# A change to a kernel

A Trainium2 kernel in raw Bass. Each change is traced through the code before it is run; then its result is given, and at the end why.

## The inputs

From the reference program:

~~~python
D_MODEL = 1024
BATCH = 1
SEQ = 256
DEPTH = 2
D_FF = 2816
CHUNK = 128
A_GROUPS = 8
A_GROUP_DIM = 128
A_WIDTH = A_GROUPS * A_GROUP_DIM
B_HEAD_DIM = 64
B_WIDTH = D_MODEL
B_HEADS = B_WIDTH // B_HEAD_DIM
DECAY_LORA = 64
AAA_LORA = 64
MV_LORA = 32
GATE_WIDTH = 2 * D_MODEL
SHIFT_WIDTH_FIRST = 3 * B_WIDTH + DECAY_LORA + AAA_LORA
SHIFT_WIDTH_REST = SHIFT_WIDTH_FIRST + MV_LORA
IN_WIDTH_FIRST = GATE_WIDTH + 2 * A_WIDTH + SHIFT_WIDTH_FIRST
IN_WIDTH_REST = GATE_WIDTH + 2 * A_WIDTH + SHIFT_WIDTH_REST
NORM_EPS = 1e-6
LN_EPS = 1e-5
GN_EPS = 64e-5
_first_inputs = first_inputs
_narrow_inputs = first_inputs
N_MIXERS = 2
HEAD_DIM = 64
FOX_HEADS = D_MODEL // HEAD_DIM
DIL_HEADS = D_MODEL // HEAD_DIM
DIL_CONFIGS = ((128, 1), (512, 4), (2048, 16))
N_DIL_GROUPS = len(DIL_CONFIGS)
ROPE_THETA = 500000.0
ROPE_DIM = HEAD_DIM // 4
Q_BLOCK = 128
EPS = 1e-6
MACARON_WEIGHT = 0.5
N_SUBLAYERS = 3
N_FOX_LAYERS = (DEPTH + 1) // 2
N_DIL_LAYERS = DEPTH // 2
def setup_inputs(seed=0):
    out = dict(first_inputs(seed))
    for name, value in second_inputs(seed + 1).items():
        if name != "x":
            out[name + "_2"] = value
    return out
def setup_inputs(seed=0):
    import zlib
    import numpy as np
    out = dict(_drawn_inputs(seed))
    spreads = {}
    factors = {'mod_b_2': 8.0,
     'norm_g_2': 8.0,
     'fox_b_f_2': 2.909,
     'fox_q_g_2': 8.0,
     'fox_k_g_2': 8.0,
     'dil_q_g_2': 8.0,
     'dil_k_g_2': 8.0}
    for name, (base, spread) in spreads.items():
        noise = np.random.default_rng([zlib.crc32(name.encode()), seed]).standard_normal(out[name].shape)
        drawn = base * np.exp(spread * noise) if base else spread * noise
        out[name] = __import__('jax').numpy.asarray(drawn.astype(out[name].dtype))
    for name, factor in factors.items():
        out[name] = (out[name] * factor).astype(out[name].dtype)
    return out
~~~

## The kernel

This version passes the check below. Parts that the changes do not touch are left out, as marked.

~~~python
import numpy as np
import concourse.bass as bass
from concourse import mybir
F32 = mybir.dt.float32
F32R = mybir.dt.float32r
I32 = mybir.dt.int32
I8 = mybir.dt.int8
ALU = mybir.AluOpType
ACT = mybir.ActivationFunctionType
AX = mybir.AxisListType
P = 128
T = 256
# ... lines 13 to 18 left out
CH = 128
NCH = T // CH
# ... lines 21 to 23 left out
FFN_UNITS = FT + DOWN_UNITS
NORM_EPS = 1e-6
LN_EPS = 1e-5
GN_EPS = 64e-5
DECAY_SCALE = float(np.exp(-0.5))
# ... lines 29 to 34 stand in the diff
AHEAD = 3
COL = {}
_at = 0
for _l in range(2):
    for _name, _n in (("ffn1_norm", 8), ("mix_norm", 8), ("ffn2_norm", 8), ("ln_g", 8), ("ln_b", 8),
                      ("mu", 26), ("a0", 8), ("v0", 8), ("k_k", 8), ("k_a", 8), ("r_k", 8),
                      ("gn_g", 8), ("gn_b", 8)):
        COL[_name, _l] = _at
        _at += _n
for _name, _n in (("final_norm", 8), ("norm_g", 48), ("c", 8), ("fox_g", 2), ("dil_g", 6), ("inv_freq", 1)):
    COL[_name] = _at
    _at += _n
# ... lines 47 to 53 stand in the diff
FIRST_HALF = ("score0", "score1", "score2", "score3", "low", "z0", "p0", "t0", "z1", "p1", "t1", "z2", "p2", "t2")
SECOND_HALF = ("z3", "p3", "t3", "z4", "p4", "t4", "z5", "p5", "rhs0", "u0", "st", "rhs1", "u1", "y")
CUM_STEP = 11
MOD_FFN = 6
# ... lines 58 to 64 left out
GROUP_STEPS = {0: "mean", 1: "square", 3: "var", 5: "invert0", 6: "invert1", 7: "root", 8: "scale", 9: "affine",
# ... lines 66 to 79 left out
        self.emptied = {"act": 0, "dve": 0}
# ... lines 81 to 86 left out
    def use(self, key, engine, at_once=True):
        self.uses[key] = (len(self.order), engine)
        self.order.append(key)
        if at_once:
            self.fill(key)
            self.empty(key)
    def empty(self, key):
        engine = self.uses[key][1]
# ... lines 95 to 110 left out
def make_plan():
# ... lines 112 to 124 left out
    for l in range(2):
# ... lines 126 to 152 left out
        for c, i, a, b in SOLVE:
# ... lines 154 to 159 left out
                p.use(("mod", MOD_AT["solve", l, c, MOD_STAGES.index(a)]), "dve")
            if a == "st":
                p.use(("y", l, c), "act", at_once=False)
            if a == "y":
                p.fill(("y", l, c))
                p.empty(("y", l, c))
            if b == "score0":
                p.use(("kbt", l, c + 1), "act")
# ... lines 168 to 174 stand in the diff
            if b and i == GATE_STEPS[0]:
                p.use(("gate", l, c + 1), "act", at_once=False)
            if b and i == GATE_STEPS[-1]:
                p.fill(("gate", l, c + 1))
# ... lines 179 to 244 left out
def build_program(nc, src, out):
    sem = {}
    def signal(name):
        sem[name] = nc.alloc_semaphore(name)
        return sem[name]
    at = [nc.sbuf_base + (-nc.sbuf_base) % 64]
    def place(name, shape, dt=F32, where=None):
        size = int(np.prod(shape[1:])) * (1 if dt == I8 else 4)
        size += -size % 32
        if where is None:
            where = at[0]
            at[0] += size
        return nc.alloc_sbuf_tensor_at(name, list(shape), dt, offset=where)
    raw = place("raw_units", [P, RAW_SLOTS, TPU * P])
    split = place("split_halves", [P, SPLIT_SLOTS, 2, HALF * P], F32R)
    x = place("x", [P, DT, T])
    h = place("h_split", [P, 2, DT, T], F32R)
    pieces_at = at[0]
# ... lines 263 to 269 stand in the diff
    gain2 = place("modulated_gain", [P, 6, DT])
    gate2 = place("residual_gate", [P, 6, DT])
    one_less_ka = place("one_less_ka", [P, 2, DT])
    rstd = place("rstd", [P, T])
    state_scale = nc.alloc_sbuf_tensor_at("state_scale", [P, 2], F32, offset=pieces_at + 2112)
    arena = at[0] + (-at[0]) % 32
    KB = 1024
# ... lines 277 to 283 stand in the diff
    k_ = over("k", [P, DT, T], 8)
    v_ = over("v", [P, DT, T], 16)
    decay = over("decay", [P, NCH, D], 24)
    a_ = over("a", [P, DT, T], 32)
# ... lines 288 to 301 left out
    e_pos = nc.alloc_sbuf_tensor_at("exp_pos", [P, NCH, CH + 1], F32, offset=pieces_at)
    e_neg = nc.alloc_sbuf_tensor_at("exp_neg", [P, NCH, CH + 1], F32, offset=pieces_at + 1056)
    gbk = (over("scores_0", [P, 4, 4 * CH], 64), over("scores_1", [P, 4, 4 * CH], 72))
    t_inv = over("inverse", [P, 2, 4, CH], 80)
# ... lines 306 to 325 stand in the diff
    logits = (over("logits_0", [P, GROUPS, 3 * P], 76.5), over("logits_1", [P, GROUPS, 3 * P], 87.5))
    pt = (over("probs_t_0", [P, GROUPS, 3 * P], 81), over("probs_t_1", [P, GROUPS, 3 * P], 92))
    cos = over("cos", [P, T], 85.5)
    sin = over("sin", [P, T], 86.5)
# ... lines 330 to 334 left out
    ls = over("log_sigmoid", [P, NCH, HEADS], 99)
    ls_t = over("log_sigmoid_t", [P, NCH, HEADS], 99.125)
    bf_b = over("b_f_rows", [P, HEADS], 99.25)
    ls_b = over("log_sigmoid_b", [P, NCH, P], 99.5)
# ... lines 339 to 343 left out
    lin = nc.alloc_psum_tensor("linear_banks", [P, 3, 512], F32)
    sv = nc.alloc_psum_tensor("solve_banks", [P, 5, 512], F32)
    def c_(name):
        a, n = CONST[name]
        return const[:, a:a + n]
    ident, mean_w, head_w, tri, mask = (c_(n) for n in ("ident", "mean", "head", "tri", "mask"))
# ... lines 350 to 352 left out
    def wide(ap, n, dim=1):
        return ap.unsqueeze(dim).to_broadcast([P, n, ap.shape[-1]])
# ... lines 355 to 362 left out
    lin_filled = signal("lin_filled")
    emptied = {"act": signal("emptied_by_act"), "dve": signal("emptied_by_dve")}
# ... lines 365 to 389 left out
    ya_temp = signal("ya_temp")
    ya_hi_ready = signal("ya_hi_ready")
    ya_ready = signal("ya_ready")
    scaled = signal("scaled")
# ... lines 394 to 399 stand in the diff
    z_ready = [signal(f"z_ready_{b}") for b in range(2)]
    p_done = [signal(f"p_done_{b}") for b in range(2)]
    turned = [signal(f"turned_{b}") for b in range(2)]
    rec_pe = signal("recurrence_products")
# ... lines 404 to 499 left out
    def wait_filled(eng, key):
        eng.wait_ge(lin_filled, PLAN.filled[key])
        return lin[:, PLAN.uses[key][0] % 3, :]
    def wait_emptied(eng, key):
        _, engine, count = PLAN.uses[key]
        eng.wait_ge(emptied[engine], count)
# ... lines 506 to 530 left out
    with nc.Block() as block:
        @block.sync
        def _(sp):
# ... lines 534 to 564 left out
            sp.dma_start(level_floats[:], src["level_masks"]).then_inc(masks_loaded, 16)
# ... lines 566 to 584 left out
        def _(pool):
            pool.wait_ge(masks_loaded, 16)
            nc.gpsimd.tensor_copy(level_masks[:], level_floats[:]).then_inc(masks_ready, 1)
# ... lines 588 to 592 left out
        def _(act):
            steps = [0]
            next_half = [0]
            def link(ins):
                steps[0] += 1
                ins.then_inc(act_step, 1)
                act.wait_ge(act_step, steps[0])
            def keep_ahead(w, ahead=AHEAD):
                while next_half[0] <= min(w + ahead, HALVES - 1):
# ... lines 602 to 606 left out
                    nc.scalar.activation(split[:, n % SPLIT_SLOTS, 0, :],
                                         raw[:, item % RAW_SLOTS, (n % 2) * HALF * P:(n % 2 + 1) * HALF * P],
                                         ACT.Copy).then_inc(hi_ready, 1)
# ... lines 610 to 620 left out
            def norm(n):
# ... lines 622 to 624 left out
                nc.scalar.activation(rstd[:], norm_bank, ACT.Sqrt, bias=c_("norm_eps")).then_inc(root_ready, 1)
# ... lines 626 to 663 left out
            def hidden_high(i, j):
                n = FT * i + j
                wait_emptied(act, ("gu", i, j))
                nc.scalar.activation(hidden[:, 0, j, :], product[:, n % 3, :], ACT.Copy).then_inc(hidden_hi, 1)
            def rwkv(l):
                base = MIX_AT[l]
                norm(3 * l + 1)
                for s in range(13):
# ... lines 672 to 676 left out
                    nc.scalar.activation(raw_shift[:, n % 2, :, 1:T + 1], pairs(bank), ACT.Copy)\
                        .then_inc(emptied["act"], 1)
# ... lines 679 to 682 left out
                for s in range(4):
                    wait_emptied(act, ("z", l, s))
                    part = decay[:, s // 2, (s % 2) * 512:(s % 2 + 1) * 512]
                    nc.scalar.activation(part, part, ACT.Sigmoid).then_inc(decay_ready, 1)
                for s in range(4):
# ... lines 688 to 691 left out
                    ins.then_inc(emptied["act"], 1)
                if l:
                    for s in range(4):
# ... lines 695 to 700 left out
                        ins.then_inc(emptied["act"], 1)
                for s in range(4):
                    keep_ahead(base + 2 * (13 + s) + 1)
                    bank = wait_filled(act, ("va", l, s))
                    nc.scalar.activation(va[:, 2 * s:2 * s + 2, :], pairs(bank), ACT.Gelu_apprx_tanh)\
                        .then_inc(emptied["act"], 1)
# ... lines 707 to 709 left out
                for s in range(4):
# ... lines 711 to 715 left out
                    if s == 3:
                        act.wait_ge(piece_used, PIECE_USED["vvar", l])
                        act.wait_ge(va_centred, 4 * l + 4)
                        nc.scalar.activation(rstd[:], norm_bank, ACT.Sqrt, bias=c_("ln_eps")).then_inc(root_ready, 1)
                    bank = wait_filled(act, ("u", l, s))
                    nc.scalar.activation(u_[:, 2 * s:2 * s + 2, :], pairs(bank), ACT.Gelu_apprx_tanh)\
                        .then_inc(emptied["act"], 1)
                for s in range(4):
                    root(bonus[:, 2 * s:2 * s + 2, :], bonus[:, 2 * s:2 * s + 2, :])
                for s in range(4):
                    bank = wait_filled(act, ("vat", l, s))
                    nc.scalar.activation(va[:, 2 * s:2 * s + 2, :], pairs(bank), ACT.Copy)\
                        .then_inc(emptied["act"], 1)
# ... lines 729 to 733 left out
                for s in range(4):
                    bank = wait_filled(act, ("vt", l, s))
                    nc.scalar.activation(v_[:, 2 * s:2 * s + 2, :], pairs(bank), ACT.Copy)\
                        .then_inc(emptied["act"], 1)
                gates = base + 2 * 21
                solve("cum", l, 0)
                for c, i, a, b in SOLVE:
                    if b and i == GATE_TAKEN:
                        bank = wait_filled(act, ("gate", l, c + 1))
                        act.wait_ge(scaled, DT * l + c + 2)
                        nc.scalar.activation(gate_sig[:, :, c + 1, :], pairs(bank), ACT.Sigmoid)\
                            .then_inc(emptied["act"], 1)
# ... lines 746 to 763 left out
                if l == 0:
                    for s in range(4):
                        bank = wait_filled(act, ("vback", l, s))
                        nc.scalar.activation(v_first[:, 2 * s:2 * s + 2, :], pairs(bank), ACT.Copy)\
                            .then_inc(emptied["act"], 1)
# ... lines 769 to 778 left out
            def group_norm(stage, l, s):
                w = slice(2 * s, 2 * s + 2)
# ... lines 781 to 783 left out
                elif stage == "root":
                    root(k_[:, w, :], k_[:, w, :])
                elif stage == "high":
                    act.wait_ge(yb_temp, 4 * l + s + 1)
                    nc.scalar.activation(yb_hi[:, w, :], r_[:, w, :], ACT.Copy).then_inc(yb_hi_ready, 1)
            def solve(stage, l, c):
                q, b = DT * l + c, c % 2
                n = q // 2
                four = lambda i: sv[:, 2 * b + i, :].rearrange("p (a t) -> p a t", a=4)
                if stage == "cum":
                    bank = wait_filled(act, ("cum", l, c))
                    cum = bank[:, 0:NCH * (CH + 1)].rearrange("p (j t) -> p j t", j=NCH)
                    if q:
                        act.wait_ge(scaled, q)
                    nc.scalar.activation(e_pos[:], cum, ACT.Exp)
                    nc.scalar.activation(e_neg[:], cum, ACT.Exp, scale=-1.0).then_inc(emptied["act"], 1)
                elif stage == "score0":
# ... lines 801 to 809 stand in the diff
                elif stage == "y":
                    bank = wait_filled(act, ("y", l, c))
                    nc.scalar.activation(r_[:, c, :], bank[:, 0:T], ACT.Copy).then_inc(emptied["act"], 1)
            def attention(l):
# ... lines 814 to 822 left out
                def qk_root(g, c):
                    bank = wait_filled(act, ("ss", l, g, c))
                    nc.scalar.activation(ssr[:, (DT * g + c) % 2, :, :], pairs(bank), ACT.Sqrt, scale=1.0 / HD,
                                         bias=c_("norm_eps")).then_inc(emptied["act"], 1)
                for g in range(ng):
                    for c in range(DT):
# ... lines 829 to 839 left out
                        ins.then_inc(emptied["act"], 1)
                        if c:
                            qk_root(g, c - 1)
                        if c % 2:
# ... lines 844 to 847 left out
                            nc.scalar.activation(vtok[:, g, :, s * 2 * P:(s + 1) * 2 * P], pairs(bank), ACT.Copy)\
                                .then_inc(emptied["act"], 1)
# ... lines 850 to 863 left out
                def high_of(c):
                    bank = wait_filled(act, ("o", l, c))
                    nc.scalar.activation(o_hi[:, c, :], bank[:, 0:T], ACT.Copy).then_inc(o_hi_ready, 1)
                exponentials(0)
                for hd in range(HEADS):
                    if hd + 1 < HEADS:
                        exponentials(hd + 1)
                    for g in range(ng):
                        m = HEADS * g + hd if l == 0 else HEADS + GROUPS * hd + g
                        act.wait_ge(pt_done, m + 1)
                        nc.scalar.activation(pt[hd % 2][:, g, :], sv[:, 3 + m % 2, 0:3 * P], ACT.Copy).then_inc(pt_ready, 1)
# ... lines 875 to 896 left out
        def _(dve):
# ... lines 898 to 900 left out
            def link(ins):
                steps[0] += 1
                ins.then_inc(dve_step, 1)
                dve.wait_ge(dve_step, steps[0])
# ... lines 905 to 971 left out
            def mod_keep(m):
                bank = wait_filled(dve, ("mod", m))
                V.tensor_tensor(mod[:, 2 * m:2 * m + 2], bank[:, 0:2], mod_b[:, 2 * m:2 * m + 2], ALU.add)\
                    .then_inc(emptied["dve"], 1)
# ... lines 976 to 980 left out
            def ffn(i):
                base = FFN_AT[i]
                norm(ffn_norm(i))
                for j in range(FT):
# ... lines 985 to 990 left out
                    V.tensor_tensor(product[:, n % 3, :], silu[:, n % 3, :], bank[:, T:2 * T], ALU.mult)\
                        .then_inc(emptied["dve"], 1)
# ... lines 993 to 1007 left out
            def residual(key, c, factor, which):
                bank = pairs(wait_filled(dve, key))
                if factor is not None:
                    V.scalar_tensor_tensor(x[:, c:c + 2, :], bank, factor, x[:, c:c + 2, :], ALU.mult, ALU.add)\
                        .then_inc(emptied["dve"], 1)
                else:
                    V.scalar_tensor_tensor(x[:, c, :], bank[:, 0, :], gate2[:, which, c:c + 1], x[:, c, :],
                                           ALU.mult, ALU.add)
                    V.scalar_tensor_tensor(x[:, c + 1, :], bank[:, 1, :], gate2[:, which, c + 1:c + 2],
                                           x[:, c + 1, :], ALU.mult, ALU.add).then_inc(emptied["dve"], 1)
            def rwkv(l):
# ... lines 1019 to 1042 left out
                for s in range(4):
                    bank = wait_filled(dve, ("z", l, s))
                    V.tensor_tensor(decay[:, s // 2, (s % 2) * 512:(s % 2 + 1) * 512], bank,
                                    w0_b[:, (s % 2) * 512:(s % 2 + 1) * 512], ALU.add).then_inc(emptied["dve"], 1)
                if l:
                    for s in range(4):
# ... lines 1049 to 1052 left out
                        V.tensor_tensor(vs, vs, diff[:], ALU.add).then_inc(v_done, 1)
# ... lines 1054 to 1059 left out
                for s in range(4):
                    bank = wait_filled(dve, ("kk", l, s))
                    V.tensor_scalar(bonus[:, 2 * s:2 * s + 2, :], pairs(bank), 1e-24, None, ALU.max)\
                        .then_inc(emptied["dve"], 1)
                bank = wait_filled(dve, ("vmean", l))
                V.tensor_copy(rstd[:], bank[:, 0:T]).then_inc(emptied["dve"], 1)
                wait_emptied(dve, ("vmean", l))
                for s in range(4):
                    w = slice(2 * s, 2 * s + 2)
                    V.tensor_tensor(va[:, w, :], va[:, w, :], wide(rstd[:], 2), ALU.subtract).then_inc(va_centred, 1)
# ... lines 1070 to 1094 left out
                for s in range(4):
                    bank = wait_filled(dve, ("sgu", l, s))
                    w = slice(2 * s, 2 * s + 2)
                    bs = bs_b[:, 2 * s * CH:(2 * s + 2) * CH].rearrange("p (g t) -> p g t", g=2)
                    bank4 = bank.rearrange("p (g j t) -> p g j t", g=2, j=NCH)
                    d4 = diff[:].rearrange("p g (j t) -> p g j t", j=NCH)
                    for j in range(NCH):
                        ins = V.tensor_tensor(d4[:, :, j, :], bank4[:, :, j, :], bs, ALU.add)
                    ins.then_inc(emptied["dve"], 1)
# ... lines 1104 to 1109 left out
                for s in range(4):
# ... lines 1111 to 1113 left out
                    for c in (2 * s, 2 * s + 1):
                        ins = V.scalar_tensor_tensor(pair[:, s % 2, c % 2, :], r_[:, c, :], col("r_k", c, l),
                                                     k_[:, c, :], ALU.mult, ALU.mult)
                    ins.then_inc(rk_ready, 1)
# ... lines 1118 to 1126 stand in the diff
                gates = base + 2 * 21
                solve("cum", l, 0)
                for c, i, a, b in SOLVE:
                    if a:
# ... lines 1131 to 1146 left out
                group_norm("mean", l, 3)
# ... lines 1148 to 1160 left out
                for s in range(4):
# ... lines 1162 to 1164 left out
                    V.tensor_tensor(diff[:], pairs(bank), gate_sig[:, 1, w, :], ALU.mult).then_inc(emptied["dve"], 1)
                    wait_emptied(dve, ("pb", l, s))
                    V.tensor_tensor(merged[:, w, :], merged[:, w, :], diff[:], ALU.add).then_inc(merged_ready, 1)
# ... lines 1168 to 1173 left out
            def first_product(l, s):
# ... lines 1175 to 1177 left out
                V.tensor_tensor(merged[:, w, :], pairs(bank), gate_sig[:, 0, w, :], ALU.mult)\
                    .then_inc(emptied["dve"], 1)
            def group_norm(stage, l, s):
                w = slice(2 * s, 2 * s + 2)
                o = k_[:, w, :]
                if stage == "mean":
                    wait_emptied(dve, ("y", l, 2 * s + 1))
                    bank = wait_filled(dve, ("gmean", l, s))
                    V.scalar_tensor_tensor(r_[:, w, :], pairs(bank), -1.0 / HD, r_[:, w, :], ALU.mult, ALU.add)\
                        .then_inc(emptied["dve"], 1)
                elif stage == "var":
                    bank = wait_filled(dve, ("gvar", l, s))
                    V.tensor_scalar(o, pairs(bank), 1.0 / HD, GN_EPS, ALU.mult, ALU.add).then_inc(emptied["dve"], 1)
# ... lines 1191 to 1203 left out
                elif stage == "bonus":
                    V.tensor_tensor(r_[:, w, :], r_[:, w, :], bonus[:, w, :], ALU.add).then_inc(yb_temp, 1)
# ... lines 1206 to 1209 left out
            def keys_of(l, s):
                o = bonus[:, 2 * s:2 * s + 2, :]
                V.reciprocal(o, o).then_inc(var_ready, 1)
                for c in (2 * s, 2 * s + 1):
                    link(V.tensor_scalar(diff[:, c % 2, :], a_[:, c, :], col("k_a", c, l),
                                         one_less_ka[:, l, c:c + 1], ALU.mult, ALU.add))
                    link(V.tensor_tensor(k_[:, c, :], k_[:, c, :], diff[:, c % 2, :], ALU.mult))
            def spatial_rest(l, s):
                w = slice(2 * s, 2 * s + 2)
# ... lines 1219 to 1221 left out
            def bonus_of(l, s):
                bank = wait_filled(dve, ("bonus", l, s))
                w = slice(2 * s, 2 * s + 2)
                V.tensor_tensor(bonus[:, w, :], pairs(bank), v_[:, w, :], ALU.mult).then_inc(emptied["dve"], 1)
            def solve(stage, l, c):
                q, b = DT * l + c, c % 2
                n = q // 2
                four = lambda i: sv[:, 2 * b + i, :].rearrange("p (a t) -> p a t", a=4)
                b4 = sv[:, 4, :]
                if stage == "cum":
                    wait_emptied(dve, ("cum", l, c))
                    if c >= 2:
                        wait_filled(dve, ("y", l, c - 2))
                    in_chunks = lambda t: t[:, c, :].rearrange("p (j t) -> p j t", j=NCH)
                    neg_incl = e_neg[:, :, 1:CH + 1]
# ... lines 1237 to 1245 stand in the diff
                        .then_inc(scaled, 1)
# ... lines 1247 to 1273 stand in the diff
                    V.tensor_copy(rh[:], b4[:, 0:P]).then_inc(rec_dve, 1)
                elif stage == "u0":
                    dve.wait_ge(rec_pe, 5 * q + 2)
                    V.tensor_scalar(nu[:], b4[:, P:2 * P], -1.0, None, ALU.mult).then_inc(rec_dve, 1)
                elif stage == "st":
                    dve.wait_ge(rec_pe, 5 * q + 3)
                    for hh in range(2):
                        w = slice(64 * hh, 64 * hh + 64)
                        ins = V.tensor_scalar(s0[w, w], b4[w, 2 * P + 64 * hh:2 * P + 64 * hh + 64],
                                              state_scale[w, b:b + 1], None, ALU.mult)
                    ins.then_inc(rec_dve, 1)
                elif stage == "rhs1":
                    dve.wait_ge(rec_pe, 5 * q + 4)
                    V.tensor_copy(rh[:], b4[:, 3 * P:4 * P]).then_inc(rec_dve, 1)
                elif stage == "u1":
                    dve.wait_ge(rec_pe, 5 * q + 5)
                    V.tensor_scalar(nu[:], b4[:, 0:P], -1.0, None, ALU.mult).then_inc(rec_dve, 1)
            def attention(l):
# ... lines 1292 to 1295 left out
                if l:
# ... lines 1297 to 1310 left out
                    V.tensor_scalar(cos[:], cos[:], -1.0, float(np.pi / 2), ALU.mult, ALU.add).then_inc(angle_ready, 1)
                    dve.wait_ge(rope_ready, 1)
                half = base
                def finish_qk(g, c):
# ... lines 1315 to 1318 left out
                    if l:
                        bank = wait_filled(dve, ("rot", l, g, c))
                        V.tensor_tensor(rot[:], pairs(bank), wide(sin[:], 2), ALU.mult).then_inc(emptied["dve"], 1)
# ... lines 1322 to 1337 left out
                if l == 0:
                    keep_ahead(half + 1)
                    bank = wait_filled(dve, ("f", 0))[:, 0:NCH * HEADS].rearrange("p (j n) -> p j n", j=NCH)
                    V.tensor_tensor(ls[:], bank, wide(bf_b[:], NCH), ALU.add).then_inc(emptied["dve"], 1)
# ... lines 1342 to 1347 left out
                def gates_of(hd):
                    V.tensor_copy(ls_b[:], ls[:, :, hd:hd + 1].to_broadcast([P, NCH, P])).then_inc(lsb_ready, 1)
# ... lines 1350 to 1364 left out
                def rest_of(c):
                    bank = wait_filled(dve, ("o", l, c))
                    dve.wait_ge(o_hi_ready, DT * l + c + 1)
                    V.tensor_tensor(o_lo[:, c, :], bank[:, 0:T], o_hi[:, c, :].bitcast(F32), ALU.subtract)\
                        .then_inc(emptied["dve"], 1)
# ... lines 1370 to 1411 left out
        def _(pe):
            M = nc.tensor.matmul
            def bank_for(key):
                n = PLAN.uses[key][0]
                if n >= 3:
                    wait_emptied(pe, PLAN.order[n - 3])
                return lin[:, n % 3, :]
# ... lines 1419 to 1425 left out
            def two_tiles(w, key, acts, ready=None):
                bank = bank_for(key)
                if ready is not None:
                    halves = [half_ready(w), half_ready(w + 1)]
                    for k in range(DT):
                        if k % 2 == 0:
                            ready(k // 2)
                        for i in range(2):
# ... lines 1434 to 1438 left out
                            if k == DT - 1:
                                ins.then_inc(halves_used if i == 0 else lin_filled, 1)
# ... lines 1441 to 1450 left out
                ins.then_inc(lin_filled, 1)
            HH = (h[:, 0, :, :], h[:, 1, :, :])
            def tokens_major(w, key, width):
# ... lines 1454 to 1469 left out
                ins.then_inc(lin_filled, 1)
# ... lines 1471 to 1486 left out
            def mod_columns(m):
# ... lines 1488 to 1491 left out
                ins.then_inc(lin_filled, 1)
            def ffn(i):
# ... lines 1494 to 1501 left out
                for d in range(4):
                    bank = bank_for(("down", i, d))
                    for e in range(2):
                        for k in range(FT):
# ... lines 1506 to 1516 left out
                            if last:
                                ins.then_inc(lin_filled, 1)
# ... lines 1519 to 1523 left out
            def transposes(key, t):
# ... lines 1525 to 1529 left out
                ins.then_inc(lin_filled, 1)
            def rwkv(l):
# ... lines 1532 to 1537 left out
                for s in range(4):
                    bank = bank_for(("z", l, s))
                    j = s // 2
                    M(bank, lora[0:64, 0, j * CH:(j + 1) * CH], w2a2[0:64, (s % 2) * 512:(s % 2 + 1) * 512],
                      start=True, stop=True).then_inc(lin_filled, 1)
                for s in range(4):
# ... lines 1544 to 1548 left out
                    ins.then_inc(lin_filled, 1)
                if l:
                    for s in range(4):
# ... lines 1552 to 1556 left out
                        ins.then_inc(lin_filled, 1)
                for s in range(4):
                    two_tiles(base + 2 * (13 + s), ("va", l, s), (HH, HH))
                for s in range(4):
# ... lines 1561 to 1563 left out
                    M(bank, head_w, pieces[:, p % 2, :, :], start=True, stop=True).then_inc(lin_filled, 1)
# ... lines 1565 to 1568 left out
                ins.then_inc(lin_filled, 1)
# ... lines 1570 to 1583 left out
                for s in range(4):
# ... lines 1585 to 1590 left out
                    ins.then_inc(lin_filled, 1)
                for s in range(4):
                    bank = bank_for(("bonus", l, s))
                    pe.wait_ge(rk_ready, 4 * l + s + 1)
                    M(bank, head_w, pair[:, s % 2, :, :], start=True, stop=True).then_inc(lin_filled, 1)
# ... lines 1596 to 1636 left out
            def gate_products(l, c, w, first, last):
# ... lines 1638 to 1646 left out
                if last == TPU:
                    ins.then_inc(lin_filled, 1)
            def group_norm(stage, l, s):
                w = slice(2 * s, 2 * s + 2)
                if stage == "mean":
                    bank = bank_for(("gmean", l, s))
                    wait_emptied(pe, ("y", l, 2 * s + 1))
                    M(bank, head_w, r_[:, w, :], start=True, stop=True).then_inc(lin_filled, 1)
                elif stage == "var":
                    bank = bank_for(("gvar", l, s))
                    pe.wait_ge(group_squared, 4 * l + s + 1)
                    M(bank, head_w, k_[:, w, :], start=True, stop=True).then_inc(lin_filled, 1)
            def solve(stage, l, c):
# ... lines 1660 to 1662 left out
                part = lambda i: slice(i * CH, (i + 1) * CH)
                lt, rbt, akt, rkt = (lambda i, a=a: gbk[b][:, i, part(a)] for a in range(4))
                v_tok = lambda j, hh: v_[:, c, j * CH + 64 * hh:j * CH + 64 * hh + 64]
                if stage == "cum":
                    bank = bank_for(("cum", l, c))
                    for j in range(NCH):
                        ins = M(bank[:, j * (CH + 1):(j + 1) * (CH + 1)], decay[:, j, c * P:(c + 1) * P], tri,
                                start=True, stop=True)
# ... lines 1671 to 1705 stand in the diff
                            ins = M(pb[:, part(i)], q_inv[:, b, i, :], z_neg[:, b, i, :], start=True, stop=True)
                        else:
                            ins = M(pb[:, part(i)], z_neg[:, b, i, :], q_inv[:, b, i, :], start=True, stop=True)
# ... lines 1709 to 1715 stand in the diff
                elif stage == "rhs0":
                    pe.wait_ge(q_final[b], n + 1)
                    for hh in range(2):
                        ins = M(b4[:, 64 * hh:64 * hh + 64], akt(2 * hh), v_tok(0, hh), start=True, stop=True)
                    ins.then_inc(rec_pe, 1)
                elif stage == "u0":
                    pe.wait_ge(rec_dve, 5 * q + 1)
                    for hh in range(2):
                        ins = M(b4[:, P + 64 * hh:P + 64 * hh + 64], q_inv[:, b, 2 * hh, :],
                                rh[:, 64 * hh:64 * hh + 64], start=True, stop=True)
                    ins.then_inc(rec_pe, 1)
                elif stage == "st":
                    pe.wait_ge(rec_dve, 5 * q + 2)
                    M(b4[:, 2 * P:3 * P], kbt[:, b, 0, :], v_[:, c, 0:P], start=True, stop=False)
                    M(b4[:, 2 * P:3 * P], kbt[:, b, 1, :], nu[:], start=False, stop=True).then_inc(rec_pe, 1)
                    y = bank_for(("y", l, c))
                    for hh in range(2):
                        w = slice(64 * hh, 64 * hh + 64)
                        M(y[w, 0:CH], v_tok(0, hh), rkt(2 * hh), start=True, stop=False)
                        M(y[w, 0:CH], nu[:, w], rbt(2 * hh), start=False, stop=True)
                elif stage == "rhs1":
# ... lines 1737 to 1748 left out
                elif stage == "y":
# ... lines 1750 to 1758 left out
                    ins.then_inc(lin_filled, 1)
            def attention(l):
# ... lines 1761 to 1764 left out
                def finish_qk(g, c):
# ... lines 1766 to 1768 left out
                    M(bank, head_w, pieces[:, p % 2, :, :], start=True, stop=True).then_inc(lin_filled, 1)
                    if l:
# ... lines 1771 to 1773 left out
                        M(bank, rope_m[:], qkg[:, (DT * g + c) % 2, :, :], start=True, stop=True).then_inc(lin_filled, 1)
# ... lines 1775 to 1820 left out
                def values_of(hd):
                    c, hh = hd // 2, hd % 2
# ... lines 1823 to 1832 left out
                    if hh:
                        ins.then_inc(lin_filled, 1)
# ... lines 1835 to 1860 left out
def constants():
    i = np.arange(P)
    const = np.zeros((P, NCONST), np.float32)
    def put(name, value):
        a, n = CONST[name]
        const[:, a:a + n] = value
    put("ident", np.eye(P))
    put("mean", 1.0 / D)
    put("head", i[:, None] // HD == i[None, :] // HD)
# ... lines 1870 to 1884 stand in the diff
    for base in (0, HD):
        for f in range(8):
            rope[base + f + 8, base + f] = -1.0
            rope[base + f, base + f + 8] = 1.0
    cum = np.concatenate([i[:, None] <= i[None, :], np.ones((P, P), bool)], 1) * np.float32(-(HD ** 0.5))
    def allowed(window, dilation):
        t, s = np.arange(T)[:, None], np.arange(T)[None, :]
        ok = (s <= t) & ((t - s) % dilation == 0) & (t - s <= window)
        m = np.where(ok, 0.0, NEG).astype(np.float32)
        return np.concatenate([m[:P, :P], m[P:, :]], 1)
    fox = allowed(T, 1)
    dil = np.stack([allowed(w, d) for w, d in ((128, 1), (512, 4), (2048, 16))], 1)
    freq = np.float32(500000.0) ** (-(np.arange(8, dtype=np.float32) * np.float32(2.0) / np.float32(16)))
    inv = np.zeros((P, 1), np.float32)
    for base in (0, 8, HD, HD + 8):
        inv[base:base + 8, 0] = freq
    return {"const": const, "level_masks": levels, "rope_m": rope, "cum_rhs": cum.astype(np.float32),
            "fox_mask": fox, "dil_mask": np.ascontiguousarray(dil), "inv_freq": inv}
def kernel(**inputs):
# ... lines 1904 to 1954 left out
    def put(key, v):
        n = v.shape[-1] // P
        cols[:, COL[key]:COL[key] + n] = column(v)
# ... lines 1958 to 1998 left out
~~~

## The check

Each version is built for the chip and then run in the instruction-level simulator with its race detector on. The run must end, and the outputs must be finite and agree with the reference within bounds. A version can fail by a data race, a semaphore race, a deadlock, NaN or inf, wrong values, a read of memory that it has not written, or a refusal by the build. The simulator fills memory that was never written with NaN and refuses most reads of bytes that still belong to an earlier tile.

## Change 1, to the kernel above

~~~diff
--- before.py
+++ after.py
@@ -29,6 +29,7 @@
 NEG = -1e30
 GROUPS = 3
 LEVELS = (2, 4, 8, 16, 32, 64)
+MASK_LEVELS = (1,) + LEVELS
 MOD_UNITS = 72
 RAW_SLOTS = 3
 SPLIT_SLOTS = 4
@@ -47,7 +48,7 @@
 NCOLS = _at
 CONST = {}
 _at = 0
-for _name, _n in (("ident", P), ("mean", P), ("head", P), ("tri", 129), ("mask", 2 * P), ("neg2", P), ("neg2t", P), ("one", 1), ("norm_eps", 1), ("ln_eps", 1)):
+for _name, _n in (("ident", P), ("mean", P), ("head", P), ("tri", 129), ("mask", 4 * P), ("one", 1), ("norm_eps", 1), ("ln_eps", 1)):
     CONST[_name] = (_at, _n)
     _at += _n
 NCONST = _at
@@ -168,7 +169,7 @@
             if b and b[:5] == "score":
                 p.use(("score", l, c + 1, int(b[5])), "dve")
             elif b == "low":
-                p.use(("low", l, c + 1), "dve")
+                p.use(("low", l, c + 1), "act")
             stage, s = group_norm_at(c, i)
             if stage in ("mean", "var"):
                 p.use(("g" + stage, l, s), "dve")
@@ -263,7 +264,7 @@
     pieces = place("squares", [P, 2, 2, T])
     v_first = place("v_first", [P, DT, T])
     const = place("constants", [P, NCONST])
-    level_masks = place("level_masks", [P, 2, len(LEVELS), P], I8)
+    level_masks = place("level_masks", [P, 2, len(MASK_LEVELS), P], I8)
     cols = place("columns", [P, NCOLS])
     mod = place("modulation", [P, 144])
     mod_b = place("modulation_bias", [P, 144])
@@ -277,7 +278,7 @@
     def over(name, shape, kb, dt=F32):
         return place(name, shape, dt, where=arena + int(kb * KB))
     hidden = over("hidden_split", [P, 2, FT, T], 0, F32R)
-    mod_acc = over("modulation_sums", [P, 2, 2 * P], 104.5)
+    mod_acc = over("modulation_sums", [P, 2, 2 * P], 104.25)
     silu = over("silu", [P, 3, T], 62)
     product = over("gated", [P, 3, T], 65)
     r_ = over("r", [P, DT, T], 0)
@@ -306,20 +307,20 @@
     q_inv = over("inverse_t", [P, 2, 4, CH], 84)
     z_neg = over("z_neg", [P, 2, 4, CH], 88)
     ar = over("alpha_rho", [P, 2, NCH, 2 * CH], 92)
-    beta = over("beta", [P, 2, NCH, CH], 96)
-    kappa = over("kappa", [P, 2, NCH, CH], 98)
-    kbt = over("kappa_beta_tok", [P, 2, 2, P], 100)
-    kb0 = over("kappa_beta_0", [P, 2, CH], 102)
-    rh = over("rhs", [P, P], 103)
-    nu = over("neg_u", [P, P], 103.5)
-    s0 = over("state", [P, P], 104)
+    beta = over("beta", [P, NCH, CH], 96)
+    kappa = over("kappa", [P, NCH, CH], 97)
+    kbt = over("kappa_beta_tok", [P, 2, 2, P], 98)
+    kb0 = over("kappa_beta_0", [P, 2, CH], 100)
+    rh = over("rhs", [P, P], 101)
+    nu = over("neg_u", [P, P], 101.5)
+    s0 = over("state", [P, P], 102)
     ya_hi = over("ya_hi", [P, DT, T], 48, F32R)
     ya_lo = over("ya_lo", [P, DT, T], 56, F32R)
     yb_hi = over("yb_hi", [P, DT, T], 8, F32R)
     yb_lo = over("yb_lo", [P, DT, T], 0, F32R)
     gate_sig = over("gate_sigmoids", [P, 2, DT, T], 32)
     merged = over("merged", [P, DT, T], 32)
-    level_floats = over("level_floats", [P, 2, len(LEVELS), P], 98)
+    level_floats = over("level_floats", [P, 2, len(MASK_LEVELS), P], 89)
     qk = over("qk", [P, GROUPS, 2 * DT, T], 0)
     vtok = over("v_tokens", [P, GROUPS, NCH, D], 48)
     amask = over("attention_mask", [P, GROUPS, 3 * P], 72)
@@ -394,6 +395,7 @@
     group_squared = signal("group_squared")
     t_ready = [signal(f"t_ready_{b}") for b in range(2)]
     q_copied = [signal(f"q_copied_{b}") for b in range(2)]
+    q_cleared = [signal(f"q_cleared_{b}") for b in range(2)]
     q_started = [signal(f"q_started_{b}") for b in range(2)]
     q_final = [signal(f"q_final_{b}") for b in range(2)]
     z_done = [signal(f"z_done_{b}") for b in range(2)]
@@ -801,9 +803,14 @@
                     bank = wait_filled(act, ("kbt", l, c))
                     nc.scalar.activation(kbt[:, b, :, :], bank[:, 0:2 * P].rearrange("p (a t) -> p a t", a=2),
                                          ACT.Copy).then_inc(emptied["act"], 1)
+                    nc.scalar.activation(q_inv[:, b, :, :], wide(ident, 4), ACT.Copy).then_inc(q_cleared[b], 1)
+                elif stage == "low":
+                    bank = wait_filled(act, ("low", l, c))
+                    nc.scalar.activation(t_inv[:, b, :, :], bank.rearrange("p (a t) -> p a t", a=4), ACT.Copy)\
+                        .then_inc(emptied["act"], 1)
                 elif stage[0] == "z":
                     act.wait_ge(z_done[b], 6 * n + int(stage[1]) + 1)
-                    nc.scalar.activation(z_neg[:, b, :, :], four(0), ACT.Copy, scale=-1.0).then_inc(z_ready[b], 1)
+                    nc.scalar.activation(z_neg[:, b, :, :], four(0), ACT.Copy).then_inc(z_ready[b], 1)
                 elif stage[0] == "t":
                     act.wait_ge(turned[b], 5 * n + int(stage[1]) + 1)
                     nc.scalar.activation(q_inv[:, b, :, :], four(0), ACT.Copy).then_inc(q_copied[b], 1)
@@ -1118,9 +1125,6 @@
                     if s:
                         bonus_of(l, s - 1)
                 bonus_of(l, 3)
-                for b in (beta, kappa):
-                    V.memset(b[0:64, 1, :, :], 0.0)
-                    V.memset(b[64:128, 0, :, :], 0.0)
                 link(V.memset(s0[:], 0.0))
                 if l == 0:
                     dve.wait_ge(masks_ready, 1)
@@ -1237,9 +1241,7 @@
                     V.tensor_tensor(ar[:, b, :, 0:CH], in_chunks(kk), e_pos[:, :, 0:CH], ALU.mult)
                     V.tensor_tensor(ar[:, b, :, CH:2 * CH], in_chunks(r_), e_pos[:, :, 1:CH + 1], ALU.mult)
                     for o, t in ((kappa, k_), (beta, a_)):
-                        for hh in range(2):
-                            w = slice(64 * hh, 64 * hh + 64)
-                            V.tensor_tensor(o[w, hh, :, :], in_chunks(t)[w], neg_incl[w], ALU.mult)
+                        V.tensor_tensor(o[:], in_chunks(t), neg_incl, ALU.mult)
                     for i, t in enumerate((k_, a_)):
                         V.tensor_tensor(kb0[:, i, :], t[:, c, 0:CH], e_neg[:, 0, 1:CH + 1], ALU.mult)
                     V.tensor_tensor(state_scale[:, b:b + 1], e_pos[:, 0, CH:CH + 1], e_neg[:, 1, 0:1], ALU.mult)\
@@ -1247,27 +1249,21 @@
                 elif stage[:5] == "score":
                     i = int(stage[5])
                     bank = wait_filled(dve, ("score", l, c, i))
-                    V.tensor_tensor(gbk[b][:, i, :].rearrange("p (a t) -> p a t", a=2),
-                                    bank.rearrange("p (a t) -> p a t", a=2), wide(mask, 2), ALU.mult)\
+                    V.tensor_tensor(gbk[b][:, 2 * (i % 2) + i // 2, :], bank, mask, ALU.mult)\
                         .then_inc(emptied["dve"], 1)
                 elif stage == "low":
-                    bank = wait_filled(dve, ("low", l, c))
-                    V.tensor_tensor(t_inv[:, b, :, :], bank.rearrange("p (a t) -> p a t", a=4),
-                                    wide(c_("neg2"), 4), ALU.mult).then_inc(emptied["dve"], 1)
-                    wait_emptied(dve, ("low", l, c))
-                    V.tensor_tensor(t_inv[:, b, :, :], t_inv[:, b, :, :], wide(ident, 4), ALU.add)\
-                        .then_inc(t_ready[b], 1)
-                    link(V.tensor_tensor(q_inv[:, b, :, :], gbk[b][:, :, 0:CH], wide(c_("neg2t"), 4), ALU.mult))
-                    V.tensor_tensor(q_inv[:, b, :, :], q_inv[:, b, :, :], wide(ident, 4), ALU.add)\
+                    dve.wait_ge(q_cleared[b], n + 1)
+                    wait_emptied(dve, ("score", l, c, 3))
+                    V.copy_predicated(q_inv[:, b, :, :], wide(level_masks[:, 1, 0, :], 4), gbk[b][:, :, 0:CH])\
                         .then_inc(q_started[b], 1)
                 elif stage[0] == "p":
                     s = int(stage[1])
                     dve.wait_ge(p_done[b], 6 * n + s + 1)
                     if s < 5:
-                        V.copy_predicated(t_inv[:, b, :, :], wide(level_masks[:, 0, s, :], 4), four(1))\
+                        V.copy_predicated(t_inv[:, b, :, :], wide(level_masks[:, 0, s + 1, :], 4), four(1))\
                             .then_inc(t_ready[b], 1)
                     else:
-                        V.copy_predicated(q_inv[:, b, :, :], wide(level_masks[:, 1, s, :], 4), four(1))\
+                        V.copy_predicated(q_inv[:, b, :, :], wide(level_masks[:, 1, s + 1, :], 4), four(1))\
                             .then_inc(q_final[b], 1)
                 elif stage == "rhs0":
                     dve.wait_ge(rec_pe, 5 * q + 1)
@@ -1671,35 +1667,40 @@
                     ins.then_inc(lin_filled, 1)
                 elif stage[:5] == "score":
                     i = int(stage[5])
-                    hh, j = i // 2, i % 2
+                    if i % 2:
+                        return
                     if i == 0:
                         pe.wait_ge(scaled, q + 1)
                         bank = bank_for(("kbt", l, c))
                         for a in range(2):
                             ins = nc.tensor.transpose(bank[:, part(a)], kb0[:, a, :], ident)
                         ins.then_inc(lin_filled, 1)
-                    bank = bank_for(("score", l, c, i))
-                    M(bank[:, 0:2 * CH], beta[:, hh, j, :], ar[:, b, j, :], start=True, stop=True)
-                    M(bank[:, 2 * CH:4 * CH], kappa[:, hh, j, :], ar[:, b, j, :], start=True, stop=True)\
-                        .then_inc(lin_filled, 1)
+                    banks = [bank_for(("score", l, c, i + hh)) for hh in range(2)]
+                    for a, t in enumerate((beta, kappa)):
+                        for hh in range(2):
+                            w = slice(64 * hh, 64 * hh + 64)
+                            ins = M(banks[hh][:, 2 * a * CH:2 * (a + 1) * CH], t[w, i // 2, :], ar[w, b, i // 2, :],
+                                    start=True, stop=True)
+                            if a:
+                                ins.then_inc(lin_filled, 1)
                 elif stage == "low":
                     bank = bank_for(("low", l, c))
+                    pe.wait_ge(q_started[b], n + 1)
                     for i in range(4):
-                        ins = M(bank[:, part(i)], ar[:, b, i % 2, 0:CH], beta[:, i // 2, i % 2, :],
-                                start=True, stop=True)
+                        ins = nc.tensor.transpose(bank[:, part(i)], q_inv[:, b, i, :], ident)
                     ins.then_inc(lin_filled, 1)
                 elif stage[0] == "z":
                     s = int(stage[1])
-                    pe.wait_ge(t_ready[b], 6 * n + s + 1)
                     if s:
+                        pe.wait_ge(t_ready[b], 5 * n + s)
                         pe.wait_ge(q_copied[b], 5 * n + s)
+                    else:
+                        wait_emptied(pe, ("low", l, c))
                     for i in range(4):
                         ins = M(zb[:, part(i)], lt(i), t_inv[:, b, i, :], start=True, stop=True)
                     ins.then_inc(z_done[b], 1)
                 elif stage[0] == "p":
                     s = int(stage[1])
-                    if s == 0:
-                        pe.wait_ge(q_started[b], n + 1)
                     pe.wait_ge(z_ready[b], 6 * n + s + 1)
                     for i in range(4):
                         if s < 5:
@@ -1709,7 +1710,7 @@
                     ins.then_inc(p_done[b], 1)
                 elif stage[0] == "t":
                     s = int(stage[1])
-                    pe.wait_ge(t_ready[b], 6 * n + s + 2)
+                    pe.wait_ge(t_ready[b], 5 * n + s + 1)
                     for i in range(4):
                         ins = nc.tensor.transpose(zb[:, part(i)], t_inv[:, b, i, :], ident)
                     ins.then_inc(turned[b], 1)
@@ -1870,15 +1871,13 @@
     mid = CH // 2 - 1
     put("tri", -DECAY_SCALE * ((i[:, None] <= np.arange(CH + 1)[None, :] - 1).astype(np.float64)
                                - (i[:, None] <= mid)))
-    put("mask", np.concatenate([i[:, None] < i[None, :], i[:, None] <= i[None, :]], 1))
-    below = (i[:, None] % 2 == 1) & (i[None, :] == i[:, None] - 1)
-    put("neg2", -1.0 * below)
-    put("neg2t", -1.0 * below.T)
+    before, upto = i[:, None] < i[None, :], i[:, None] <= i[None, :]
+    put("mask", np.concatenate([-1.0 * before, upto, before, upto], 1))
     put("one", 1.0)
     put("norm_eps", NORM_EPS)
     put("ln_eps", LN_EPS)
-    levels = np.zeros((P, 2, len(LEVELS), P), np.float32)
-    for s, m in enumerate(LEVELS):
+    levels = np.zeros((P, 2, len(MASK_LEVELS), P), np.float32)
+    for s, m in enumerate(MASK_LEVELS):
         b = (i[:, None] // m % 2 == 1) & (i[None, :] // m == i[:, None] // m - 1)
         levels[:, 0, s], levels[:, 1, s] = b, b.T
     rope = np.zeros((P, P), np.float32)
~~~

### Trace

1. The hunks, in order.
 - `MASK_LEVELS` adds level 1.
 - CONST: "mask" becomes 4P, and "neg2"/"neg2t" go.
 - Plan: ("low") is emptied by "act".
 - `level_masks` gets 7 levels; `mod_acc` moves to 104.25.
 - `beta`/`kappa` lose their head axis; `kbt`..`s0` move down; `level_floats` goes to 89.
 - New semaphores `q_cleared[b]`.
 - ACT: identity into `q_inv` at score0, a "low" copy into `t_inv`, and "z" without scale -1.
 - DVE: the zero memsets go, full-width `kappa`/`beta`, a new mask product and `gbk` index, and a predicated copy at "low".
 - PE: scores issued in pairs at even i, "low" as transposes, `t_ready` counts of 5 per n.
 - `constants()` follows these.

2. Sizes. Const columns: 2P+P+P = 4P, unchanged. `level_masks` grows from 2·6·128 = 1536 to 1792 bytes, so the arena moves up 256 bytes while `mod_acc` moves down 0.25 KB: its end is unchanged. `beta` is 2·128·4 = 1 KB (96–97), `kappa` 97–98, `kbt` 2 KB (98–100), `kb0` 100–101, `rh` 101–101.5, `nu` 101.5–102, `s0` 102–102.5. No overlap among these.

3. `level_floats` is 2·7·128·4 = 7168 bytes, 89–96 KB, over `z_neg` and `ar`. Can they be written before Pool has read it? DVE does `dve.wait_ge(masks_ready, 1)` at l == 0 before `solve("cum", l, 0)`, and `z_neg` follows from DVE's scores through PE. These two close. Some other occupants of 89–96 are in lines left out.

4. Algebra. Old `gbk` held before·S, and `z_neg` carried the minus sign. The new mask is [-before, upto, before, upto], so `lt` is negative and the plain "z" copy gives the same `z_neg`. `levels[:, 1, 0]` at m = 1 is the old `below.T`; identity with -S copied there equals the old `q_inv`, and its transpose equals the old `t_inv`. `akt`, `rbt`, `rkt` keep their signs. Index: i = 0,1,2,3 now means (j,hh) = (0,0),(0,1),(1,0),(1,1), and `2 * (i % 2) + i // 2` gives 0,2,1,3 = 2hh+j, the layout that `akt(2 * hh)` expects.

5. The K = 64 products. `t[w, i // 2, :]` and `ar[w, b, i // 2, :]` both start at partition 0 or 64, so they are separate row tiles. The Trainium skill's PSUM page says different row tiles must not write one bank at once. hh = 0 goes to `banks[0]`, hh = 1 to `banks[1]`; the two plan positions differ by less than three or force a wait for emptying. No same-bank collision here.

6. `q_inv` and `t_inv` ordering. ACT's identity write follows the wait for the kbt fill, which PE issued after the previous same-parity u1 reads. DVE's predicated copy waits `q_cleared[b] >= n + 1` and `wait_emptied(dve, ("score", l, c, 3))`, so its own `gbk` writes have landed. PE transposes after `q_started`, ACT copies after the low fill, and z0 waits for low emptied.

7. Counts. `t_ready` rises only at p0..p4, five per n. z1 waits 5n+1 (after p0), z5 waits 5n+5, t0 waits 5n+1, t4 waits 5n+5. All match. p0 lost its `q_started` wait, but the low transposes on the same queue already made it.

8. The shared `lin_filled` counter. `wait_filled` compares with `PLAN.filled[key]`, numbered in plan order, so PE must increment in that order. The plan hunk still uses score i at step i, followed in the same step by:
 `stage, s = group_norm_at(c, i)` / `if stage in ("mean", "var"): p.use(("g" + stage, l, s), "dve")`.
Does anything fall between score0 and score1? `GROUP_STEPS = {0: "mean", 1: "square", 3: "var", ...`. The body of `group_norm_at` is left out. However, `solve("y")` for chunk 2s+1 ends at i = 13, and DVE runs `group_norm("mean", l, 3)` after the loop, which fits key 0 meaning i = 0 of the next chunk, for s = 0, 1, 2 at c = 2, 4, 6.

9. Running c = 2, i = 0 on that reading. Plan order: kbt (n), score0 (n+1), gmean (n+2), then at i = 1 score1 (n+3). With the kbt fill at F, the filled values are score0 F+1, gmean F+2, score1 F+3. The old PE issued in that order. The new PE, inside "score0", takes `banks = [bank_for(("score", l, c, i + hh)) for hh in range(2)]` and increments twice with `ins.then_inc(lin_filled, 1)`: F+1 and F+2 are now score0 and score1. gmean's product comes after and gives F+3.

10. Does that stall? `bank_for` score1 at n+3 waits for kbt emptied, which ACT does at score0. No stall. A mod unit at i = 1 as well would put score1 at n+4, waiting for score0 emptied before score0 has been issued, which would hang; `MOD_STAGES` is left out, so this stays open.

11. Is the early count covered by something else? DVE's mean does `wait_emptied(dve, ("y", l, 2 * s + 1))`, which is about ACT's copy of y, then `wait_filled(dve, ("gmean", l, s))` at F+2. That is met when score1 completes, while `M(bank, head_w, r_[:, w, :], ...)` into the gmean bank is issued after it. Nothing orders DVE's read of that bank, or its rewrite of `r_[:, w, :]`, behind this product. A PSUM read against a TensorE write in one bank and quadrant is a collision by the Trainium skill's PSUM page, and `r_` is rewritten while it is PE's moving operand.

12. Steps 2 and 3: score2, score3, then gvar at i = 3 after score3. Issuing score3 at i = 2 keeps that order, unless a mod unit comes in at i = 3. y (taken at i = 10, filled at 13) and cum (`CUM_STEP = 11`) lie away from the scores.

13. Weighing. The arithmetic, the new handshakes and the row tiling hold. The early issue of score1 without a change to the plan order is the fault: gmean's fill count is reached by another product. It rests on `group_norm_at` placing "mean" at step 0 beside score0, which the printed table supports. A hang through an unseen mod stage is possible but less supported. The forecast is a data race on the linear bank and `r_`.

Verdict before the run: it fails with a data race (chance of passing: 33 in 100).

### Result

The version failed with a data race.

~~~text
PsumBankConflict: PSUM bank conflict (core 0): DVE READ(linear_banks) and the earlier PE WRITE(linear_banks) both use PSUM bank 2, partitions 0-31, and nothing orders them: the earlier instruction is PE instruction #3137 and engine DVE is only synchronized with PE instructions through #3136.
Prior Instruction I-16486 :  PE Matmult wait:S[emptied_by_act]>=48 out=[dt.float32@linear_banks_set+1024:[[1536, 128], [1, 512]]] in=[dt.float32@r_69_set:[[2048, 128], [1, 512]], dt.float32@constants_55_set+256:[[1028, 128], [1, 128]]] start_tensor_calc=True stop_tensor_calc=True tile_size=(128, 128) tile_position=(0, 0)  update:S[lin_filled]++1
Current Instruction I-7252 : DVE TensorScalarPtr wait:S[lin_filled]>=120 out=[dt.float32@r_69_set:[[2048, 128], [1, 512]]] in=[dt.float32@linear_banks_set+1024:[[1536, 128], [1, 512]], -0.015625, dt.float32@r_69_set:[[2048, 128], [1, 512]]] op0=AluOpType.mult reverse0=False op1=AluOpType.add reverse1=False apply_transpose=False is_tensor_scalar_addr=False is_scalar_tensor_tensor=True is_tensor_tensor_scan=False negate_second_output=False  update:S[emptied_by_dve]++1
~~~

## Trying a fix

Steps 9, 11 and 13 found this. PE #3137, waiting `emptied_by_act` >= 48, is the `head_w` product over `r_` into bank 2. DVE's `lin_filled` >= 120 is gmean's planned count, reached by score1. The plan must fill score1 first, while DVE's emptying order stays.

~~~diff
--- before.py
+++ after.py
@@ -168,5 +168,9 @@
                 p.use(("kbt", l, c + 1), "act")
             if b and b[:5] == "score":
-                p.use(("score", l, c + 1, int(b[5])), "dve")
+                if int(b[5]) % 2 == 0:
+                    for hh in range(2):
+                        p.use(("score", l, c + 1, int(b[5]) + hh), "dve", at_once=False)
+                        p.fill(("score", l, c + 1, int(b[5]) + hh))
+                p.empty(("score", l, c + 1, int(b[5])))
             elif b == "low":
                 p.use(("low", l, c + 1), "act")
~~~

Both score banks are now taken and numbered where PE issues them, so gmean gets the count of its own product. Each `p.empty` stays at its old step, because DVE still empties score0, gmean, score1. Score1 takes position n+2 and gmean n+3, which waits only for kbt. A gate or modulation bank left open across these steps could still stall, and later layers may hide another fault, but neither is likely. Chance of passing: 85 in 100.

The patched version passed the check.

The run confirms that numbering both fills at the even step closes the race in the simulator; the patched version was not run on a chip. It cures the fault, adds no semaphore and keeps the paired issue. It changes the bank positions as well as the fill counts, so gmean's `bank_for` now waits for the emptying of kbt. The forecast's "waits only for kbt" holds for `bank_for`; the product also has `wait_emptied(pe, ("y", l, 2 * s + 1))`. DVE's emptying order, and the place of gmean's product after the scores in PE's step, were inferred, because the loop lines are left out; the pass agrees with both.

## Why change 1 failed

A count in `PLAN.filled` stands for one product only while PE increments `lin_filled` in the order in which the plan fills the keys. Before the change, PE issued one score product per step, and the plan filled one score key per step, so the two orders agreed.

A chip would be exposed too. The Trainium skill's PSUM page states that a TensorE write and a VectorE read in one bank and quadrant at the same time raise an error, and that the read mostly returns wrong data.

The trace in hindsight. The forecast was right. Steps 8, 9 and 11 decided it, and they hold. The reading rested on the left-out body of `group_norm_at`, inferred from `GROUP_STEPS`; the result bears it out. Step 10's possible hang through a mod unit did not come first, and the patched version, which takes both score keys in one step, does not settle it for the failing one. Step 5's row tiles in different banks drew no report, and the patched version keeps those products.

To carry over. When a change makes an engine issue two products together that share one completion counter with other work, check that the plan numbers their fills in the same new order, with nothing left between them, and that the emptying counts still follow the order of the engine that empties the banks.
